# A change to a kernel

A Trainium2 kernel in raw Bass. Each change is traced through the code before it is run; then its result is given, and at the end why.

## The inputs

From the reference program:

~~~python
D_MODEL = 1024
BATCH = 1
SEQ = 256
DEPTH = 2
GRID_W = 64
CTX_LEN = 256
N_MIXERS = 3
N_LAYERS_A = (DEPTH + 2) // N_MIXERS
N_LAYERS_B = (DEPTH + 1) // N_MIXERS
N_LAYERS_C = DEPTH // N_MIXERS
N_MOD = 6
HEAD_DIM = 64
N_HEADS = D_MODEL // (2 * HEAD_DIM)
V_HEAD_DIM = 2 * HEAD_DIM
Q_BLOCK = 128
ROPE_THETA = 10000.0
D_FF = 4 * D_MODEL
HYENA_EMB_DIM = 33
HYENA_FILTER_ORDER = 64
HYENA_SHORT_WIDTH = 3
HYENA_DECAY_TARGET = 1e-2
HYENA_FAST_DECAY_PCT = 0.3
HYENA_SLOW_DECAY_PCT = 1.5
CONV_WIDTH = 31
NORM_EPS = 1e-6
LN_EPS = 1e-5
DEPTH_2 = 1
MIX = D_MODEL // 2
GM_CHUNK = 128
GM_GROUPS = 4
GM_GW = MIX // GM_GROUPS
CONV_WIDTH_2 = 4
LRU_BLOCKS = 8
LRU_BW = MIX // LRU_BLOCKS
LRU_C = 8.0
N_HEADS_2 = 8
HEAD_DIM_2 = MIX // N_HEADS_2
N_KV = 2
HPG = N_HEADS_2 // N_KV
CMP_LEN = 32
CMP_STRIDE = 16
SLC_LEN = 64
SLC_TOPN = 8
WIN = 512
NSA_Q = N_HEADS_2 * HEAD_DIM_2
NSA_KV = N_KV * HEAD_DIM_2
POOL_WINDOWS = (2, 4, 8, 16)
POOL_GROUPS = len(POOL_WINDOWS)
EPS = 1e-6
def setup_inputs(seed=0):
    out = dict(first_inputs(seed))
    for name, value in second_inputs(seed + 1).items():
        if name != "x":
            out[name + "_2"] = value
    return out
def setup_inputs(seed=0):
    import zlib
    import numpy as np
    out = dict(_drawn_inputs(seed))
    spreads = {}
    factors = {'hy_b_short': 2.827,
     'hy_b_out': 29.431,
     'gm_norm_g_2': 32.541,
     'gm_b_2': 27.744,
     'lru_ba_2': 64.0,
     'lru_bx_2': 51.35,
     'cmp_pe_2': 59.614,
     'pool_scale_2': 22.033,
     'router_b_group_2': 56.104,
     'router_b_expert_2': 42.949,
     'final_norm_g_2': 8.366,
     'attn_subln': 3.244,
     'hy_b_in': 4.776,
     'conv_b_2': 6.045,
     'lru_wa_2': 3.603,
     'norm2_g_2': 8.0}
    for name, (base, spread) in spreads.items():
        noise = np.random.default_rng([zlib.crc32(name.encode()), seed]).standard_normal(out[name].shape)
        drawn = base * np.exp(spread * noise) if base else spread * noise
        out[name] = jnp.asarray(drawn.astype(out[name].dtype))
    for name, factor in factors.items():
        out[name] = (out[name] * factor).astype(out[name].dtype)
    return out
~~~

## The kernel

This version passes the check below. Parts that the changes do not touch are left out, as marked.

~~~python
from contextlib import ExitStack
import math
import numpy as np
import concourse.bass as bass
from concourse import mybir
F32 = mybir.dt.float32
F32R = mybir.dt.float32r
ACT = mybir.ActivationFunctionType
ALU = mybir.AluOpType
AX = mybir.AxisListType.X
P = 128
D = 1024
KT = D // P
T = 256
TT = T // P
DFF = 4096
HEADS = 8
RING = 3
CW = 2048
EXPERTS = 16
DENSE = 4
# ... lines 22 to 69 left out
    after = {w: 1 for w in range(12)}
# ... lines 71 to 78 left out
        for _ in range(after.get(w, 0)):
# ... lines 80 to 84 left out
STREAM, AT, MODS = weight_stream()
N_CHUNKS = len(STREAM)
I_QKV, I_AO, I_MLP0, I_HY, I_HO, I_MLP1, I_PROJ, I_BR, I_WO, I_MOE = (AT[w] for w in (0, 12, 16, 48, 60, 64, 96, 112, 136, 140))
# ... lines 88 to 130 left out
def shape_constants():
# ... lines 132 to 141 left out
    first = (p % 32) < 16
# ... lines 143 to 185 left out
def program(nc, A, out):
    n_chunks = N_CHUNKS
    stack = ExitStack()
    sems = {}
    def s(name):
        if name not in sems:
            sems[name] = stack.enter_context(nc.semaphore(name))
        return sems[name]
# ... lines 194 to 204 left out
    def cuts(tag, step):
        n = dict(turns_of[step])[tag]
        return [(c, slice(KT // n * c, KT // n * (c + 1))) for c in range(n)]
    def nth(tag, step, count):
        before = 0
        for t, n in turns_of[step]:
            if t == tag:
                return s(step), before + count
            before += n
        raise KeyError((tag, step))
# ... lines 215 to 239 left out
    def routed(eng, step, n=None):
# ... lines 241 to 258 left out
    with stack:
        def alloc(where, name, shape, dt=F32):
            return where.enter_context(nc.sbuf_tensor(name, [P, *shape], dt))
        raw = alloc(stack, "raw", [RING, CW])
        macc = alloc(stack, "macc", [RING, 256])
        whi = alloc(stack, "whi", [RING, CW], F32R)
        wlo = alloc(stack, "wlo", [RING, CW], F32R)
        h = alloc(stack, "h", [KT, T])
        uhi = alloc(stack, "uhi", [KT, T], F32R)
        ulo = alloc(stack, "ulo", [KT, T], F32R)
        y = alloc(stack, "y", [KT, T])
        with ExitStack() as st:
            sq = alloc(st, "sq", [KT, T])
        slot_out = alloc(stack, "slot_out", [2, D], F32R)
        std = alloc(stack, "std", [T])
        rstd = alloc(stack, "rstd", [T])
        par = alloc(stack, "par", [NPAR])
        con = alloc(stack, "con", [NCONST])
        modv = alloc(stack, "modv", [96, 2])
        coef = alloc(stack, "coef", [10, KT])
        small = alloc(stack, "small", [64])
# ... lines 280 to 285 stand in the diff
            kbuf = alloc(st, "kbuf", [HEADS, 2 * T])
            vbuf = alloc(st, "vbuf", [4, D])
            with ExitStack() as st2:
# ... lines 289 to 338 left out
        with ExitStack() as st:
# ... lines 340 to 345 left out
            wrhi = alloc(st, "wrhi", [KT, 20], F32R)
            wrlo = alloc(st, "wrlo", [KT, 20], F32R)
# ... lines 348 to 359 left out
            first_chunk = st.enter_context(nc.sbuf_tensor("first_chunk", [P, EXPERTS], mybir.dt.int32))
            ranked = alloc(st, "ranked", [4, EXPERTS])
            weigh2 = alloc(st, "weigh2", [TT, ROUTED, 2], F32R)
# ... lines 363 to 369 stand in the diff
            xlo = alloc(st, "xlo", [KT, T], F32R)
        def pcol(name, a=0, k=None):
            c0, n = PCOL[name]
            return par[:, c0 + a:c0 + (a + k if k else n)]
# ... lines 374 to 377 left out
        def over_tiles(x, n):
            return x.unsqueeze(1).to_broadcast([P, n, x.shape[1]])
        def over_cols(x, w):
            return x.unsqueeze(2).to_broadcast([P, x.shape[1], w])
        def f32(x):
            return x.bitcast(F32)
        def mod_scale(layer, part, who):
            return modv[:, layer * 48 + part * 8:layer * 48 + part * 8 + 8, who]
# ... lines 386 to 402 left out
        pair_x = ((xhi, xlo), (uhi, ulo))
# ... lines 404 to 413 left out
        cmp_t = sq[0:NCMP].rearrange("p a c -> p (a c)").rearrange("p (u q) -> p u q", u=16)
        cmp_p = sq[:, 0, 0:2 * HEADS * NCMP].rearrange("p (t h n) -> p t h n", t=TT, h=HEADS)
        nsa_e = mixb[:, 0:4, :].rearrange("p (a b) k -> p a b k", a=2)
        nsa_t = mixb[:, 4:8, :]
        slot_of = {n: MT * b for b, n in enumerate(BRANCH_ORDER)}
        TAPS_BANK = {(0, 0): 2, (0, 1): 4, (1, 0): 4, (1, 1): 6}
        SPEC_BANK = {(0, 0): 6, (0, 1): 2, (1, 0): 6, (1, 1): 4}
        CONV_BANKS = ((2, 3, 4, 5), (6, 7, 0, 1))
        MID = {t: (2 * (t - 9) if t < 15 else t - 3) for t in range(9, 22)}
        END = {**{t: 2 * (t - 9) + 1 for t in range(9, 15)}, 21: 19}
        block = stack.enter_context(nc.Block())
        @block.sync
        def _(sp):
            W = A["weights"]
# ... lines 428 to 449 left out
            for x in range(1, EXPERTS):
                chunk = sp.value_load(first_chunk[0:1, x - 1:x], min_val=I_MOE, max_val=expert_at(EXPERTS - 1))
# ... lines 452 to 458 left out
            for c, part in cuts("final", "normed"):
                sp.wait_ge(*nth("final", "normed", c + 1))
                sp.dma_start(out[:, part, :], y[:, part, :]).then_inc(s("stored"), 16)
            sp.wait_ge(s("stored"), 16 * len(cuts("final", "normed")))
        @block.gpsimd
        def _(pool):
            pool.wait_ge(s("chunk_used"), I_HY)
# ... lines 466 to 480 left out
            pool.wait_ge(s("chunk_used"), I_MOE)
# ... lines 482 to 485 left out
        def _(pe):
            mm = nc.tensor.matmul
            def three(o, w0, w1, x0, x1, first, last, **kw):
                mm(o, w0, x0, start=first, stop=False, **kw)
                mm(o, w1, x0, start=False, stop=False, **kw)
                return mm(o, w0, x1, start=False, stop=last, **kw)
            def three_rows(mm, o, a0, a1, w0, w1, first, last):
                mm(o, a0, w0, start=first, stop=False)
                mm(o, a0, w1, start=False, stop=False)
                return mm(o, a1, w0, start=False, stop=last)
            def idle_work(bank, n):
                for _ in range(n):
                    mm(ps[:, bank, 0:T], ones, ccol("cos"), start=True, stop=True)
            def weights_ready(i, n=None, step=0):
                pe.wait_ge(s("lo_ready"), up(i + 1, n, step))
            def used(ins):
                ins.then_inc(s("chunk_used"), 1)
            def tiles(i, bank_of, xs, kts=8, width=2, cols=T, k0=0, first=True, last=True, x_wait=None, between=None):
                sl = i % RING
                span = P * width
                for m in range(width):
                    for x_i, (x0, x1) in enumerate(xs):
                        o = bank_of(m, x_i)
                        for k in range(kts):
                            if callable(x_wait):
                                if m == 0:
                                    x_wait(k)
                            elif x_wait and m == 0:
                                tag = x_wait[x_i] if len(xs) > 1 else x_wait
                                for c, part in cuts(tag, "lo"):
                                    if part.start == k:
                                        pe.wait_ge(*nth(tag, "lo", c + 1))
                            w = k * span + m * P
                            ins = three(o, whi[:, sl, w:w + P], wlo[:, sl, w:w + P], x0[:, k0 + k, :], x1[:, k0 + k, :],
                                        first and k == 0, last and k == kts - 1)
# ... lines 521 to 526 stand in the diff
                for x0, x1 in xs:
                    for t0 in range(TT):
                        o = out_of(tt)
                        tt += 1
                        for k in range(KT):
                            w0, w1 = (w[:, sl, k * 256:k * 256 + ncols] for w in (whi, wlo))
                            a0, a1 = (x[:, k, t0 * P:(t0 + 1) * P] for x in (x0, x1))
                            mm(o, a0, w0, start=k == 0, stop=False)
                            mm(o, a0, w1, start=False, stop=False)
                            ins = mm(o, a1, w0, start=False, stop=k == KT - 1)
                return ins
            def modulation(i, q, n=None, step=0, turn=0):
# ... lines 539 to 542 left out
                used(ins)
            def sum_part(tag, bank, c, src=sq):
                _, part = cuts(tag, "squares")[c]
                pe.wait_ge(*nth(tag, "squares", c + 1))
                for k in range(part.start, part.stop):
                    ins = mm(ps[:, bank, 0:T], ones, src[:, k, :], start=k == 0, stop=k == KT - 1)
                if part.stop == KT:
                    ins.then_inc(s("sumsq"), 1)
            def sum_squares(tag, bank, src=sq):
                for c, _ in cuts(tag, "squares"):
                    sum_part(tag, bank, c, src)
# ... lines 554 to 599 left out
            def sum_quarters(tag, bank):
# ... lines 601 to 603 left out
                pe.wait_ge(*nth(tag, "squares", 4))
# ... lines 605 to 614 left out
            for i, g, q in items(I_QKV, I_ATT):
# ... lines 616 to 622 left out
                if g < 4:
                    ins = tiles(i, lambda m, x_i: ps[:, b + m, (1 - x_i) * T:(2 - x_i) * T], [lat, con_x],
                                x_wait=("x", "ctx") if g == 0 else None)
# ... lines 626 to 663 left out
            def spread_head_roots():
                pe.wait_ge(s("o_copied"), HEADS)
                pe.wait_ge(s("mod_drained"), mods_before(I_AO) + 1)
                pe.wait_ge(s("o_rstd"), 1)
                for hd in range(HEADS):
                    ins = mm(ps[:, 4 + hd // 2, (hd % 2) * T:(hd % 2 + 1) * T], ident[0:HEADS, hd:hd + 1].to_broadcast([HEADS, P]),
# ... lines 670 to 682 left out
                if u % 2 == 0 and u < 2 * HEADS:
                    modulation(I_ATT + u // 2, MODS.index(I_ATT + u // 2))
            sum_head_squares(6)
# ... lines 686 to 705 stand in the diff
                        if g is None:
                            modulation(i, q, n, len(body), len(body) - slots)
# ... lines 708 to 714 stand in the diff
                    used(tiles(i0 + len(body) * turns + r, lambda m, _: ps[:, r, m * T:(m + 1) * T], [(uhi, ulo)]))
                pe.wait_ge(*mlp_nth(tag, "free", 16 + slots))
                idle_work(6, 5)
                for i, g, q in items(*out_span(layer)):
# ... lines 719 to 727 left out
                    used(tiles(i, lambda m, _: ps[:, 2 * (m0 % 2) + m, 0:T], [(hid_hi, hid_lo)], k0=8 * kg,
                               first=kg == 0, last=kg == 3))
                sum_quarters(tag, 4)
                idle_work(6, 10)
            mlp(0, "mlp0", I_MLP0)
            def turn_v(j):
# ... lines 734 to 738 left out
                for m in range(2):
                    for t0 in range(TT):
                        ins = nc.tensor.transpose(ps[:, 2 + j % 2, (2 * m + t0) * P:(2 * m + t0 + 1) * P],
# ... lines 742 to 753 stand in the diff
                    filter_taps(0, g - 1)
                if g in (4, 5):
                    filter_spec(0, g - 4)
# ... lines 757 to 760 left out
                    turn_v(g - 6)
                if g in (8, 9):
                    filter_spec(1, g - 8)
            pe.wait_ge(s("vtok_stored"), 4)
            for half in range(2):
                pe.wait_ge(s("spec_stored"), 4)
                if half:
                    pe.wait_ge(s("hy_drained"), 12)
                for k in range(4):
                    for t0 in range(TT):
                        ins = mm(ps[:, CONV_BANKS[half][k], :], dft[:, t0, k * P:(k + 1) * P], vtok[:, t0, half * 512:half * 512 + 512],
                                 start=t0 == 0, stop=t0 == 1)
                ins.then_inc(s("vspec"), 1)
            for half in range(2):
                pe.wait_ge(s("yspec_ready"), half + 1)
                for m in range(4):
# ... lines 777 to 783 stand in the diff
            def compress():
                pe.wait_ge(s("blocks_ready"), 1)
                pe.wait_ge(s("cmp_loaded"), 16 * 2)
                for c in range(2):
                    for l in range(CMP_LEN):
                        for g in range(2):
                            a = slice(g * HD, (g + 1) * HD)
# ... lines 791 to 793 left out
            def compress_out():
                pe.wait_ge(s("cmp_gelu"), 1)
                for g in range(2):
                    a = slice(g * HD, (g + 1) * HD)
# ... lines 798 to 802 left out
            def nsa_scores(u):
                j, g, qt = head(u)
                a = slice(g * HD, (g + 1) * HD)
# ... lines 806 to 821 left out
            def nsa_values(u):
# ... lines 823 to 827 left out
                for b in range(2):
                    for k in range(qt + 1):
                        n = b * (qt + 1) + k
                        mm(o, vsw[:, k, b * P + g * HD:b * P + (g + 1) * HD], nsa_t[:, 2 * (u % 2) + n // 2, (n % 2) * P:(n % 2 + 1) * P],
# ... lines 832 to 838 stand in the diff
                    pe.wait_ge(s("proj_drained"), g - 3)
                weights_ready(i)
                if g in (4, 12, 13):
                    ins = by_token(i, lambda tt: ps[:, g % 4, tt * 256:tt * 256 + 256], [u_parts])
# ... lines 843 to 849 stand in the diff
                if g == 4:
                    compress_out()
            def beside(t):
# ... lines 853 to 874 left out
                if t == 6:
                    pe.wait_ge(s("gm_ready"), 1)
                    pe.wait_ge(s("rec_tanh"), 2)
                    for qt in range(2):
                        for g in range(2):
                            a = slice(g * HD, (g + 1) * HD)
# ... lines 881 to 897 left out
            for t in range(24):
# ... lines 899 to 913 left out
                if g < 4:
                    used(tiles(i, lambda m, _: ps[:, 6 + g % 2, m * T:(m + 1) * T], [u_parts], between=mid))
                else:
                    used(tiles(i, lambda m, _: ps[:, 6 + m // 2, (m % 2) * T:(m % 2 + 1) * T], [(yhi, ylo)], kts=MT, width=4, k0=MT * n,
                               between=mid))
                if t in END:
                    attend(END[t])
                beside(t)
            pe.wait_ge(s("nsa_out_hi"), 4)
# ... lines 923 to 938 stand in the diff
                i = expert_at(x) + c
                weights_ready(i)
                used(tiles(i, lambda m, _: ps[:, c, m * T:(m + 1) * T], [u_parts]))
            def dense_down(x, j):
# ... lines 943 to 946 left out
                sl = i % RING
                for m, half in ((0, 0), (2, 0), (0, 1), (1, 0), (1, 1), (2, 1), (3, 0), (3, 1)):
                    pe.wait_ge(s("moe_hid"), 2 * x + half + 1)
                    o = ps[:, 4 + 2 * j + m // 2, (m % 2) * T:(m % 2 + 1) * T]
                    for k in (2 * half, 2 * half + 1):
                        w = k * 512 + m * P
                        ins = three(o, whi[:, sl, w:w + P], wlo[:, sl, w:w + P], ehi[:, k, :], elo[:, k, :], k == 0, k == 3)
                used(ins)
# ... lines 955 to 968 left out
            def spread_row(o, one):
                mm(o, one.to_broadcast([EXPERTS, P]), cbt[0:EXPERTS, 0, :], start=True, stop=False)
                return mm(o, one.to_broadcast([EXPERTS, P]), cbt[0:EXPERTS, 1, :], start=False, stop=True)
# ... lines 972 to 1062 left out
            def slot_rows(r, c):
                i, bank = expert_at(DENSE + r) + c, c // 2
                weights_ready(i)
                sl = i % RING
                o = ps[:, bank, (c % 2) * 256:(c % 2 + 1) * 256]
                x0, x1 = (x[:, :, (r % 2) * P:(r % 2 + 1) * P] for x in pair_x[r // 2 % 2])
# ... lines 1069 to 1088 left out
            def slot_down(r, j):
# ... lines 1090 to 1092 left out
                sl = i % RING
# ... lines 1094 to 1127 left out
        def _(act):
            fn = nc.scalar.activation
            def split(i, n=None, step=0):
                if i >= n_chunks and n is None or i in MODS:
                    return
                sl = i % RING
                if n is None:
                    act.wait_ge(s(f"raw_loaded{raw_slot(i)}"), 16 * raw_loads(i))
                else:
                    act.wait_ge(s(f"raw_loaded{sl}"), up(16 * (i // RING + 1), n, 16 * step // RING))
                if i >= RING:
                    act.wait_ge(s("chunk_used"), up(i - RING + 1, n, step))
                fn(whi[:, sl, :], raw_at(i) if n is None else raw[:, sl, :], ACT.Copy).then_inc(s("hi_ready"), 1)
# ... lines 1141 to 1143 left out
            eps = ccol("eps")
            def squares(tag, src, dst=sq):
                for c, part in cuts(tag, "squares"):
                    fn(dst[:, part, :], src[:, part, :], ACT.Square).then_inc(s("squares"), 1)
            def root_ahead():
                fn(small[:, 60:61], eps, ACT.Sqrt)
            def root(tag, bank):
                act.wait_ge(*nth(tag, "sumsq", 1))
                fn(std[:], ps[:, bank, 0:T], ACT.Sqrt, bias=eps, scale=1.0 / D).then_inc(s("std"), 1)
            def high(tag, src, dst, shift=None):
                for c, part in cuts(tag, "hi"):
                    act.wait_ge(*nth(tag, "normed", c + 1))
                    if shift is None:
                        ins = fn(dst[:, part, :], src[:, part, :], ACT.Copy)
                    else:
                        for k in range(part.start, part.stop):
                            ins = fn(dst[:, k, :], src[:, k, :], ACT.Identity, bias=shift[:, k:k + 1])
                    ins.then_inc(s("hi"), 1)
            def next_squares(tag, prev, dst=sq):
                for c, part in cuts(tag, "squares"):
                    act.wait_ge(*nth(prev, "h", c + 1))
# ... lines 1165 to 1170 stand in the diff
            root("x", 4)
            act.wait_ge(s("ctx_loaded"), 16)
            squares("ctx", ctx, y)
            split(0)
            high("x", y, uhi, mod_scale(0, 0, 0))
            root("ctx", 5)
# ... lines 1177 to 1182 left out
            act.wait_ge(*nth("x", "lo", 4))
# ... lines 1184 to 1186 left out
            for i, g, q in items(I_QKV, I_ATT):
# ... lines 1188 to 1192 left out
                if g < 4:
                    ins = fn(kbuf[:, 2 * g:2 * g + 2, :], ps[:, b:b + 2, :], ACT.Copy)
                elif g < 8:
                    ins = fn(qbuf[:, 2 * (g - 4):2 * (g - 4) + 2, :], ps[:, b, :].rearrange("p (m t) -> p m t", m=2), ACT.Copy)
                else:
                    v0 = (g - 8) * 256
                    ins = fn(vbuf[:, :, v0:v0 + 256], ps[:, b:b + 2, :].rearrange("p b (t c) -> p (b t) c", t=2), ACT.Copy)
# ... lines 1200 to 1203 left out
            def exps(u):
# ... lines 1205 to 1207 left out
                for p in range(2):
                    ins = fn(ebuf[:, u % 2, p, :], ps[:, 2 * (u % 2) + p, :], ACT.Exp, scale=SCALE,
# ... lines 1210 to 1212 left out
            def head_roots():
                act.wait_ge(s("o_sumsq"), 1)
                fn(std[0:HEADS, :], ps[0:HEADS, 0, 0:T], ACT.Sqrt, bias=eps[0:HEADS, :], scale=1.0 / P).then_inc(s("o_std"), 1)
            fn(small[:, 24:26], small[:, 22:24], ACT.Exp).then_inc(s("lam_exps"), 1)
            for u in range(2 * HEADS + 4):
                if u < 2 * HEADS:
                    exps(u)
                if 2 <= u <= 2 * HEADS + 1:
# ... lines 1221 to 1224 left out
                    fn(atb[:, (v // 2) % 2, :, (v % 2) * P:(v % 2 + 1) * P], ps[:, 4 + v % 2, :].rearrange("p (k q) -> p k q", k=4),
                       ACT.Copy).then_inc(s("att_copied"), 1)
                if u % 2 == 0 and u < 2 * HEADS:
                    split(I_ATT + u // 2 + RING)
                if u >= 5 and u % 2:
# ... lines 1230 to 1232 left out
                    fn(obuf[:, hd, :], ps[:, 6, 0:T], ACT.Copy).then_inc(s("o_copied"), 1)
            root_ahead()
            head_roots()
            for c in range(4):
                act.wait_ge(s("o_normed"), c + 1)
                fn(uhi[:, 2 * c:2 * c + 2, :], obuf[:, 2 * c:2 * c + 2, :], ACT.Copy).then_inc(s("o_hi"), 1)
# ... lines 1239 to 1260 left out
            def relu_squared(tag, g, c, n=None, step=0):
# ... lines 1262 to 1267 left out
                fn(dst, r2, ACT.Copy).then_inc(s("mlp_hid_hi"), 1)
# ... lines 1269 to 1304 left out
            def store_spec(half, kind):
                act.wait_ge(s("filter_spec"), 2 * half + kind + 1)
                fn(spec[:, 2 * kind:2 * kind + 2, half * 512:half * 512 + 512],
                   ps[:, SPEC_BANK[half, kind]:SPEC_BANK[half, kind] + 2, :], ACT.Copy).then_inc(s("spec_stored"), 1)
            def turned(j):
                act.wait_ge(s("v_turned"), j + 1)
                fn(vtok[:, :, 2 * j * P:(2 * j + 2) * P].rearrange("p t (m c) -> p m t c", m=2),
                   ps[:, 2 + j % 2, :].rearrange("p (m t c) -> p m t c", m=2, t=TT), ACT.Copy).then_inc(s("vtok_stored"), 1)
# ... lines 1313 to 1315 left out
            act.wait_ge(*nth("hy_in", "lo", 4))
            act.dma_start(y[:].rearrange("p a c -> p (a c)"), A["decay"].rearrange("p t c -> p (t c)")).then_inc(s("decay_loaded"), 16)
            for g in range(12):
# ... lines 1319 to 1323 left out
                first = (16, 8, 0)[g // 4] + 2 * (g % 4)
                for m in range(2):
                    ins = fn(zpad[:, g % 2, m, 1:T + 1], ps[:, g % 2, m * T:(m + 1) * T], ACT.Identity, bias=pcol("hy_b_in", first + m, 1))
                ins.then_inc(s("hy_drained"), 1)
# ... lines 1328 to 1335 left out
            for half in range(2):
                a = slice(4 * half, 4 * half + 4)
                act.wait_ge(*nth("hy", "normed", half + 1))
                fn(uhi[:, a, :], hv[:, a, :], ACT.Copy).then_inc(s("hi"), 1)
# ... lines 1340 to 1346 left out
            def part(name, b, src):
                act.wait_ge(s(name + "_ready"), 1)
                fn(yhi[:, b:b + MT, :], src, ACT.Copy).then_inc(s(name + "_hi"), 1)
# ... lines 1350 to 1353 left out
            fn(lru[:, 1, :], lru[:, 0, :], ACT.Exp, scale=-1.0).then_inc(s("lam_exp"), 1)
            for g in range(16):
# ... lines 1356 to 1362 left out
                elif g == 1:
                    fn(ksw[:], halves(src), ACT.Copy).then_inc(s("proj_drained"), 1)
                elif g in (2, 3):
                    fn(qn[:, a, :], halves(src), ACT.Copy).then_inc(s("proj_drained"), 1)
                elif g == 4:
                    fn(vsw[:], halves(src), ACT.Copy).then_inc(s("proj_drained"), 1)
                elif g == 5:
                    fn(gates[:], halves(src)[:, :, 0:24], ACT.Tanh, scale=0.5).then_inc(s("proj_drained"), 1)
                elif g in (6, 7):
                    fn(rec[:, a, 3:3 + T], halves(src), ACT.Copy).then_inc(s("proj_drained"), 1)
                elif g in (8, 9):
                    fn(gate[:, a, :], halves(src), ACT.Gelu_apprx_tanh).then_inc(s("proj_drained"), 1)
                elif g in (10, 11):
                    fn(xd[:, a, 16:16 + T], halves(src), ACT.Copy).then_inc(s("proj_drained"), 1)
# ... lines 1377 to 1385 left out
                if g == 5:
                    act.wait_ge(s("cmp_out"), 1)
                    fn(kc[:, 0:NCMP], ps[:, 5, 0:NCMP], ACT.Copy)
                    fn(vc[0:NCMP, :].rearrange("p (g d) -> p g d", g=2), ps[0:NCMP, 6:8, 0:HD], ACT.Copy).then_inc(s("cmp_stored"), 1)
# ... lines 1390 to 1393 left out
            fn(sm[:, 2:4], sm[:, 0:2], ACT.Sqrt, bias=eps, scale=1.0 / MIX).then_inc(s("v_std"), 1)
            def beside(t):
# ... lines 1396 to 1408 left out
                if t == 3:
# ... lines 1410 to 1412 left out
                    fn(mixb[:, 0:4, :], mixb[:, 0:4, :], ACT.Exp, scale=-1.0).then_inc(s("decay_ready"), 1)
# ... lines 1414 to 1418 left out
                if t == 6:
                    act.wait_ge(s("cmp_shifted"), 1)
                    fn(cmp_p, cmp_p, ACT.Exp, scale=SCALE).then_inc(s("cmp_exp"), 1)
                if t == 8:
                    act.wait_ge(s("cmp_turned"), 1)
                    fn(cmp_t, ps[0:NCMP, 0:4, :].rearrange("p b (u q) -> p (b u) q", u=4), ACT.Copy).then_inc(s("cmp_t_ready"), 1)
            def attend(u):
                if u < 16:
# ... lines 1427 to 1430 left out
                    for b in range(2):
                        w = 4 * (u % 2) + b
                        ins = fn(nsa_e[:, u % 2, b, 0:(qt + 1) * P], ps[:, u % 2, b * T:b * T + (qt + 1) * P], ACT.Exp, scale=SCALE,
                                 bias=sm[:, 8 + w:9 + w], accum_out=sm[:, 16 + w:17 + w])
                    ins.then_inc(s("nsa_exps"), 1)
                if 2 <= u <= 17:
# ... lines 1437 to 1441 left out
                    fn(nsa_t[:, 2 * (v % 2):2 * (v % 2) + n // 2, :].rearrange("p a c -> p (a c)"), ps[:, 2 + v % 2, 0:n * P], ACT.Copy)\
                        .then_inc(s("nsa_copied"), 1)
                if u >= 7 and (u - 3) % 4 == 0 or u == 19:
                    j = (u - 3) // 4 - 1
                    act.wait_ge(s("nsa_out"), 4 * j + 4)
                    fn(yhi[:, slot_of[2] + j, :], ps[:, 4 + j % 2, 0:T], ACT.Copy).then_inc(s("nsa_out_hi"), 1)
            for t in range(24):
# ... lines 1449 to 1453 left out
                if g < 4:
                    if n:
                        act.wait_ge(s("gated_free"), 2 * n - 1 + g // 2)
                    fn(gated[:, 2 * g:2 * g + 2, :], halves(ps[:, 6 + g % 2, :]), ACT.Tanh, scale=0.5).then_inc(s("mg_tanh"), 1)
# ... lines 1458 to 1464 left out
            for c, part in cuts("merged", "hi"):
                act.wait_ge(*nth("merged", "normed", c // 2 + 1))
                fn(uhi[:, part, :], y[:, part, :], ACT.Copy, scale=0.5).then_inc(s("hi"), 1)
            for g in range(4):
                product(I_WO + g)
                if g:
                    split(I_WO + g - 1 + RING)
# ... lines 1472 to 1480 stand in the diff
            fn(ro[:, 2], ro[:, 1], ACT.Exp).then_inc(s("group_exp"), 1)
            act.wait_ge(s("top_gap"), 1)
            fn(ro[:, 12, :, 0:1], ro[:, 11, :, 0:1], ACT.Exp).then_inc(s("top_exp"), 1)
# ... lines 1484 to 1488 left out
            def expert_high(x, j):
                act.wait_ge(s("moe_weighted"), 2 * x + j + 1)
                fn(ehi[:, 2 * j:2 * j + 2, :], hmid[:, 2 * j:2 * j + 2, :], ACT.Copy).then_inc(s("moe_hi"), 1)
            def gathered_high(p, c):
                act.wait_ge(s("gathered"), 4 * p + c + 1)
                fn(pair_x[p % 2][0][:, 2 * c:2 * c + 2, :], halves(ps[:, piece_bank(p, c), :]), ACT.Copy).then_inc(s("x_hi"), 1)
            for x in range(DENSE):
# ... lines 1496 to 1498 left out
                if x == 0:
                    fn(pick[0:EXPERTS, :], ident[0:EXPERTS, 0:EXPERTS], ACT.Copy)
                    act.wait_ge(*routed("pe", "combine_turned"))
                    fn(cbt[0:EXPERTS, 0, :], ps[0:EXPERTS, 5, 0:T], ACT.Copy).then_inc(s("routed_by_act"), 1)
                silu(x, 1)
                split(c0 + 1 + RING)
                if x == 0:
                    act.wait_ge(*routed("pe", "places_turned"))
                    fn(placet[0:EXPERTS, :], ps[0:EXPERTS, 5, T:2 * T], ACT.Copy).then_inc(s("routed_by_act"), 1)
                split(c0 + 2 + RING)
                if x == 0:
                    act.wait_ge(*routed("pe", "dense_spread"))
                    fn(comb[:, 0, :], ps[:, 5, 0:T], ACT.Copy)
                    fn(comb[:, 1:3, :], halves(ps[:, 7, :]), ACT.Copy).then_inc(s("routed_by_act"), 1)
                for j in range(2):
                    expert_high(x, j)
# ... lines 1515 to 1521 stand in the diff
                    for b in range(4):
                        act.wait_ge(*routed("pe", "inputs_turned", b))
                        fn(utok_hi[:, b // 2, (b % 2) * 512:(b % 2 + 1) * 512], ps[:, b, :], ACT.Copy).then_inc(s("routed_by_act"), 1)
# ... lines 1525 to 1529 left out
            for r in range(ROUTED):
# ... lines 1531 to 1538 left out
                fn(slot_hi, ps[:, 2, :].rearrange("p (f s) -> p f s", f=4), ACT.Copy).then_inc(s("moe_hi"), 1)
# ... lines 1540 to 1543 left out
                for j in range(2):
                    product(c0 + 4 + j)
                    fn(slot_y[0][:, 512 * j:512 * j + 512], ps[:, 2 + j, :], ACT.Copy).then_inc(s("y_hi"), 1)
# ... lines 1547 to 1549 left out
            root("final", 0)
        @block.vector
        def _(dve):
            tt, ts, stt = nc.vector.tensor_tensor, nc.vector.tensor_scalar, nc.vector.scalar_tensor_tensor
            chain = Chain(dve, "dve_chain")
            def split(i, n=None, step=0):
                if i >= n_chunks and n is None:
                    return
                sl = i % RING
                if i in MODS:
                    weigh(i, n, step)
                    return
                dve.wait_ge(s("hi_ready"), up(weights_up_to(i), n, weights_up_to(i + step) - weights_up_to(i)))
                tt(wlo[:, sl, :], raw_at(i) if n is None else raw[:, sl, :], f32(whi[:, sl, :]), ALU.subtract).then_inc(s("lo_ready"), 1)
            def weigh(i, n, step):
                sl = i % RING
                dve.wait_ge(s(f"raw_loaded{sl}"), up(16 * (i // RING + 1), n, 16 * step // RING))
# ... lines 1567 to 1588 left out
            def low(tag, src, hi, lo, shift=None):
                for c, part in cuts(tag, "lo"):
                    dve.wait_ge(*nth(tag, "hi", c + 1))
# ... lines 1592 to 1596 left out
                    ins.then_inc(s("lo"), 1)
            def prenorm(tag, src, dst, gain):
                if tag != "x":
                    dve.wait_ge(*nth(tag, "std", 1))
                    chain(nc.vector.reciprocal(rstd[:], std[:]))
                for c, part in cuts(tag, "normed"):
                    for k in range(part.start, part.stop):
                        ins = stt(dst[:, k, :], src[:, k, :], gain[:, k:k + 1], rstd[:], ALU.mult, ALU.mult)
                    ins.then_inc(s("normed"), 1)
            def add_quarter(tag, c):
                if c:
                    dve.wait_ge(*nth(tag, "squares", c + 1))
# ... lines 1609 to 1611 left out
            def postnorm(tag, slot):
                dve.wait_ge(*nth(tag, "std", 1))
                chain(nc.vector.reciprocal(rstd[:], std[:]))
                marks = []
                def add(c, part):
                    dve.wait_ge(chain.sem, marks[c])
                    tt(h[:, part, :], h[:, part, :], y[:, part, :], ALU.add).then_inc(s("h"), 1)
# ... lines 1619 to 1632 left out
            for j in range(4):
# ... lines 1634 to 1644 left out
                if j == 2:
                    dve.wait_ge(*nth("x", "std", 1))
# ... lines 1647 to 1649 left out
            tt(modv[:, 0:START_TILES, :], ps[:, 7, 0:2 * START_TILES].rearrange("p (m w) -> p m w", m=START_TILES),
               over_cols(pcol("b_mod", 0, START_TILES), 2), ALU.add).then_inc(s("mod_drained"), 1)
# ... lines 1652 to 1654 left out
            dve.wait_ge(*nth("ctx", "sumsq", 1))
# ... lines 1656 to 1712 left out
            chain(ts(small[:, 27:28], pcol("subln"), 1.0 - LAM_INIT, None, ALU.mult))
# ... lines 1714 to 1721 left out
            modulated(I_AO)
            gate_of(2, pcol("mix_post", 0, 8), 0, 2)
            scale_of(3, pcol("mlp_pre", 0, 8), 0, 4)
            dve.wait_ge(s("o_std"), 1)
            nc.vector.reciprocal(rstd[0:HEADS, :], std[0:HEADS, :]).then_inc(s("o_rstd"), 1)
            def normed_heads(c):
                a = slice(2 * c, 2 * c + 2)
# ... lines 1729 to 1731 left out
            def low_heads(c):
                a = slice(2 * c, 2 * c + 2)
                dve.wait_ge(s("o_hi"), c + 1)
                tt(ulo[:, a, :], obuf[:, a, :], f32(uhi[:, a, :]), ALU.subtract).then_inc(s("o_lo"), 1)
# ... lines 1736 to 1738 left out
                    low_heads(c - 1)
            low_heads(3)
            for g in range(3):
# ... lines 1742 to 1759 stand in the diff
                    for i, g, q in body:
                        if g is not None:
                            low_squared(tag, g, g, n, slots)
# ... lines 1763 to 1766 left out
                for r in range(rest):
                    low_squared(tag, r, slots * turns + r)
                    split(i0 + len(body) * turns + r + RING)
# ... lines 1770 to 1778 left out
                gate_of(4, pcol("mlp_post", 8 * layer, 8), layer, 5)
                postnorm(tag, 4)
                split(last_out(layer) + RING)
                late.extend(range(last_out(layer) + 1, out_span(layer)[1]))
            mlp(0, "mlp0", I_MLP0)
            def short_conv(g):
                first = (16, 8, 0)[g // 4] + 2 * (g % 4)
                a = slice(2 * (g % 4), 2 * (g % 4) + 2)
                dst = (hv[:, a, :], hx1[:], hx0[:, a, :])[g // 4]
                dve.wait_ge(s("hy_drained"), g + 1)
                if 5 <= g <= 7:
                    dve.wait_ge(s("v_ready"), g - 4)
                for m in range(2):
                    ins = ts(dst[:, m, :], zpad[:, g % 2, m, 0:T], pcol("hy_w_short", first + m, 1), pcol("hy_b_short", first + m, 1),
                             ALU.mult, ALU.add)
                chain(ins)
                for tap in (1, 2):
                    for m in range(2):
                        ins = stt(dst[:, m, :], zpad[:, g % 2, m, tap:T + tap], pcol("hy_w_short", 24 * tap + first + m, 1), dst[:, m, :],
# ... lines 1798 to 1848 left out
            for half in range(2):
                for m in range(4):
# ... lines 1851 to 1853 left out
                    ins.then_inc(s("conv_taken"), 1)
                dve.wait_ge(s("conv_taken"), 4 * half + 4)
# ... lines 1856 to 2038 left out
            for t in range(24):
# ... lines 2040 to 2043 left out
                if g >= 4:
                    a = slice(4 * (g - 4), 4 * (g - 4) + 4)
# ... lines 2046 to 2063 left out
            for c, part in cuts("merged", "lo"):
                dve.wait_ge(*nth("merged", "hi", c + 1))
                stt(ulo[:, part, :], y[:, part, :], 0.5, f32(uhi[:, part, :]), ALU.mult, ALU.subtract).then_inc(s("lo"), 1)
            split(I_WO + RING - 1)
            for g in range(4):
                dve.wait_ge(s("chunk_used"), I_WO + g + 1)
                a = slice(2 * g, 2 * g + 2)
                ins = tt(h[:, a, :], h[:, a, :], halves(ps[:, g, :]), ALU.add)
                ins.then_inc(s("h"), 1)
# ... lines 2073 to 2081 stand in the diff
                return ro[:, k, :, 0:n]
            def wide(x, n=4):
                return x.to_broadcast([P, TT, n])
            def first_of(dst, src, top, tmp, tmp_top):
                chain(tt(row(tmp), src, wide(top), ALU.is_equal))
                chain(tt(row(tmp), row(tmp), order4[:].unsqueeze(1).to_broadcast([P, TT, 4]), ALU.mult))
# ... lines 2088 to 2090 left out
            chain(tt(lg[:], ps[:, 4, 0:64].rearrange("p (t c) -> p t c", t=2)[:, :, 0:20], rb[:].unsqueeze(1).to_broadcast([P, TT, 20]), ALU.add))
# ... lines 2092 to 2152 left out
            def tokens_of_slots(b, bank):
                dve.wait_ge(*routed("pe", "places_spread", b))
                ts(selt[:, 2 * b:2 * b + 2, :], halves(ps[:, bank, :]), mcol("own"), None, ALU.is_equal).then_inc(s("routed_by_dve"), 1)
            def gathered_low(p, c):
                dve.wait_ge(s("x_hi"), 4 * p + c + 1)
                a = slice(2 * c, 2 * c + 2)
                hi, lo = pair_x[p % 2]
                tt(lo[:, a, :], halves(ps[:, piece_bank(p, c), :]), f32(hi[:, a, :]), ALU.subtract).then_inc(s("x_lo"), 1)
# ... lines 2161 to 2234 left out
def laid_out(x):
# ... lines 2236 to 2238 left out
    for i, (name, lead, r0, rows, cols) in enumerate(STREAM):
        m = a[name][lead]
        lo, n = cols[0], len(cols)
# ... lines 2242 to 2280 left out
    aps = {n: nc.dram_tensor(n + "_in", v.shape, mybir.dt.from_np(v.dtype), kind="ExternalInput").ap()
           for n, v in arrays.items()}
# ... lines 2283 to 2287 left out
~~~

## The check

Each version is built for the chip and then run in the instruction-level simulator with its race detector on. The run must end, and the outputs must be finite and agree with the reference within bounds. A version can fail by a data race, a semaphore race, a deadlock, NaN or inf, wrong values, a read of memory that it has not written, or a refusal by the build. The simulator fills memory that was never written with NaN and refuses most reads of bytes that still belong to an earlier tile.

## Change 1, to the kernel above

~~~diff
--- before.py
+++ after.py
@@ -280,6 +280,7 @@
         cvec = alloc(stack, "cvec", [KT, 2])
         csil = alloc(stack, "csil", [KT, 2])
         hdn = alloc(stack, "hdn", [T])
+        zero = alloc(stack, "zero", [1], F32R)
         ps = stack.enter_context(nc.psum_tensor("ps", [P, 8, 512], F32))
         with ExitStack() as st:
             qbuf = alloc(st, "qbuf", [HEADS, T])
@@ -363,7 +364,6 @@
             slot_w = alloc(st, "slot_w", [ROUTED])
             utok_hi = alloc(st, "utok_hi", [TT, D], F32R)
             utok_lo = alloc(st, "utok_lo", [TT, D], F32R)
-            zero = alloc(st, "zero", [1], F32R)
             sel = alloc(st, "sel", [TT, ROUTED, P], F32R)
             selt = alloc(st, "selt", [ROUTED, T], F32R)
             xhi = alloc(st, "xhi", [KT, T], F32R)
@@ -521,6 +521,29 @@
                     if between and m == width // 2 - 1:
                         between()
                 return ins
+            def by_parts(step, tag, k):
+                for c, part in cuts(tag, step):
+                    if part.start == k:
+                        pe.wait_ge(*nth(tag, step, c + 1))
+            def open_bank(o, w):
+                mm(o, w, zero[:].to_broadcast([P, o.shape[1]]), start=True, stop=False)
+            def tiles_hi_first(i, bank, x0, x1, hi_part, lo_part):
+                sl = i % RING
+                o = [ps[:, bank, m * T:(m + 1) * T] for m in range(2)]
+                wk = lambda w, k, m: w[:, sl, k * 256 + m * P:k * 256 + (m + 1) * P]
+                open_bank(ps[:, bank, :], wk(whi, 0, 0))
+                for k in range(KT):
+                    hi_part(k)
+                    for m in range(2):
+                        mm(o[m], wk(whi, k, m), x0[:, k, :], start=False, stop=False)
+                        mm(o[m], wk(wlo, k, m), x0[:, k, :], start=False, stop=False)
+                for k in range(KT):
+                    lo_part(k)
+                    for m in range(2):
+                        ins = mm(o[m], wk(whi, k, m), x1[:, k, :], start=False, stop=k == KT - 1 and m == 1)
+                return ins
+            def stage_first(i, bank, tag):
+                return tiles_hi_first(i, bank, uhi, ulo, lambda k: by_parts("hi", tag, k), lambda k: by_parts("lo", tag, k))
             def by_token(i, out_of, xs, ncols=256):
                 sl = i % RING
                 tt = 0
@@ -686,20 +709,22 @@
             sum_head_squares(7).then_inc(s("o_sumsq"), 1)
             idle_work(3, 8)
             spread_head_roots()
-            def head_parts(k):
-                if k % 2 == 0:
-                    pe.wait_ge(s("o_lo"), k // 2 + 1)
-            def out_rows(tag, i0, xs=(uhi, ulo), x_wait=None):
+            def head_parts(step):
+                def wait(k):
+                    if k % 2 == 0:
+                        pe.wait_ge(s(step), k // 2 + 1)
+                return wait
+            def out_rows(tag, i0, first):
                 for g in range(4):
                     weights_ready(i0 + g)
-                    used(tiles(i0 + g, lambda m, _: ps[:, g, m * T:(m + 1) * T], [xs], x_wait=x_wait if g == 0 else None))
+                    used(tiles(i0 + g, lambda m, _: ps[:, g, m * T:(m + 1) * T], [(uhi, ulo)]) if g else first(i0))
                 sum_quarters(tag, 4)
-            idle_work(3, 6)
-            out_rows("post0", I_AO, x_wait=head_parts)
+            idle_work(3, 4)
+            out_rows("post0", I_AO, lambda i: tiles_hi_first(i, 0, uhi, ulo, head_parts("o_hi"), head_parts("o_lo")))
             idle_work(6, 10)
             def mlp(layer, tag, i0):
                 sum_squares(tag + "_in", 5)
-                idle_work(6, 13)
+                idle_work(6, 9)
                 slots, turns, rest, body = mlp_plan(layer)
                 with pe.Fori(0, turns) as n:
                     for i, g, q in body:
@@ -708,7 +733,7 @@
                             continue
                         pe.wait_ge(*mlp_nth(tag, "free", up(g + 1, n, slots)))
                         weights_ready(i, n, len(body))
-                        used(tiles(i, lambda m, _: ps[:, g, m * T:(m + 1) * T], [(uhi, ulo)], x_wait=tag + "_in" if g == 0 else None))
+                        used(tiles(i, lambda m, _: ps[:, g, m * T:(m + 1) * T], [(uhi, ulo)]) if g else stage_first(i, g, tag + "_in"))
                 for r in range(rest):
                     pe.wait_ge(*mlp_nth(tag, "free", slots * turns + r + 1))
                     weights_ready(i0 + len(body) * turns + r)
@@ -742,12 +767,12 @@
                                                   hv[:, 2 * j + m, t0 * P:(t0 + 1) * P], ident)
                 ins.then_inc(s("v_turned"), 1)
             sum_squares("hy_in", 5)
-            idle_work(6, 13)
+            idle_work(6, 9)
             for g in range(12):
                 if g >= 2:
                     pe.wait_ge(s("hy_drained"), g - 1)
                 weights_ready(I_HY + g)
-                used(tiles(I_HY + g, lambda m, _: ps[:, g % 2, m * T:(m + 1) * T], [(uhi, ulo)], x_wait="hy_in" if g == 0 else None))
+                used(tiles(I_HY + g, lambda m, _: ps[:, g % 2, m * T:(m + 1) * T], [(uhi, ulo)]) if g else stage_first(I_HY, 0, "hy_in"))
                 if g == 0:
                     pe.wait_ge(s("mod_drained"), mods_before(I_HY) + 1)
                 if g in (1, 2):
@@ -777,7 +802,7 @@
                     for k in range(4):
                         ins = mm(ps[:, CONV_BANKS[half][m], 0:T], yspec[:, half, k, m * P:(m + 1) * P], idft[:, k, :], start=k == 0, stop=k == 3)
                     ins.then_inc(s("conv"), 1)
-            out_rows("post1", I_HO, x_wait="hy")
+            out_rows("post1", I_HO, lambda i: stage_first(i, 0, "hy"))
             idle_work(6, 13)
             mlp(1, "mlp1", I_MLP1)
             u_parts = (uhi, ulo)
@@ -832,7 +857,7 @@
                            start=n == 0, stop=False)
                 mm(o, vc[0:NCMP, g * HD:(g + 1) * HD], cmp_t[:, qt * 8 + g * 4 + j, :], start=False, stop=True).then_inc(s("nsa_out"), 1)
             sum_squares("mix_in", 5)
-            idle_work(6, 12)
+            idle_work(6, 9)
             for g in range(16):
                 i = I_PROJ + g
                 if g >= 4:
@@ -843,7 +868,7 @@
                 elif g == 5:
                     ins = by_token(i, lambda tt: ps[:, g % 4, tt * 256:tt * 256 + 24], [u_parts], 24)
                 else:
-                    ins = tiles(i, lambda m, _: ps[:, g % 4, m * T:(m + 1) * T], [u_parts], x_wait="mix_in" if g == 0 else None)
+                    ins = tiles(i, lambda m, _: ps[:, g % 4, m * T:(m + 1) * T], [u_parts]) if g else stage_first(i, 0, "mix_in")
                 used(ins)
                 if g == 2:
                     compress()
@@ -923,16 +948,22 @@
             idle_work(3, 16)
             for g in range(4):
                 weights_ready(I_WO + g)
-                used(tiles(I_WO + g, lambda m, _: ps[:, g, m * T:(m + 1) * T], [u_parts], x_wait="merged" if g == 0 else None))
+                used(tiles(I_WO + g, lambda m, _: ps[:, g, m * T:(m + 1) * T], [u_parts]) if g else stage_first(I_WO, 0, "merged"))
             idle_work(6, 3)
             sum_quarters("moe_in", 5)
-            idle_work(6, 14)
-            pe.wait_ge(*nth("moe_in", "lo", 4))
+            idle_work(6, 11)
             pe.wait_ge(s("router_lo"), 1)
-            for t0 in range(TT):
+            open_bank(ps[:, 4, 0:64], whi[:, I_MOE % RING, 0:P])
+            for part in ("hi", "lo"):
                 for k in range(KT):
-                    a0, a1 = (x[:, k, t0 * P:(t0 + 1) * P] for x in u_parts)
-                    ins = three_rows(mm, ps[:, 4, t0 * 32:t0 * 32 + 20], a0, a1, wrhi[:, k, :], wrlo[:, k, :], k == 0, k == KT - 1)
+                    by_parts(part, "moe_in", k)
+                    for t0 in range(TT):
+                        o, a = ps[:, 4, t0 * 32:t0 * 32 + 20], slice(t0 * P, (t0 + 1) * P)
+                        if part == "hi":
+                            mm(o, uhi[:, k, a], wrhi[:, k, :], start=False, stop=False)
+                            mm(o, uhi[:, k, a], wrlo[:, k, :], start=False, stop=False)
+                        else:
+                            ins = mm(o, ulo[:, k, a], wrhi[:, k, :], start=False, stop=k == KT - 1 and t0 == 1)
             ins.then_inc(s("router"), 1)
             pe.wait_ge(*nth("mixed", "h", 4))
             def dense_rows(x, c):
@@ -1165,6 +1196,7 @@
                     fn(dst[:, part, :], h[:, part, :], ACT.Square).then_inc(s("squares"), 1)
             act.wait_ge(s("small_loaded"), 16 * 4)
             fn(csil[:], cvec[:], ACT.Tanh, scale=0.5).then_inc(s("c_tanh"), 1)
+            fn(zero[:], eps, ACT.Copy, scale=0.0)
             act.wait_ge(s("x_loaded"), 16)
             act.wait_ge(s("lam_sums"), 1)
             squares("x", h)
@@ -1472,9 +1504,9 @@
                 part = cuts("moe_in", "squares")[g][1]
                 act.wait_ge(*nth("mixed", "h", g + 1))
                 fn(sq[:, part, :], h[:, part, :], ACT.Square).then_inc(s("squares"), 1)
-            root("moe_in", 5)
             act.wait_ge(s("router_loaded"), 64)
             fn(wrhi[:], wr[:], ACT.Copy).then_inc(s("router_hi"), 1)
+            root("moe_in", 5)
             high("moe_in", y, uhi)
             split(I_WO + 3 + RING)
             act.wait_ge(s("group_shifted"), 1)
@@ -1515,7 +1547,6 @@
                 split(c0 + 3 + RING)
                 if x == 0:
                     act.wait_ge(*routed("dve", "ranked_copied"))
-                    fn(zero[:], eps, ACT.Copy, scale=0.0)
                     fn(weigh2[:, :, :, 0], ranked[:, 2:4, DENSE - 1:EXPERTS - 1], ACT.Copy).then_inc(s("routed_by_act"), 1)
                 split(c0 + 4 + RING)
                 if x == 1:
@@ -1742,18 +1773,20 @@
                 split(I_AO + g + RING)
                 add_quarter("post0", g)
             postnorm("post0", 2)
-            split(I_AO + 3 + RING)
             def low_squared(tag, g, c, n=None, step=0):
                 dve.wait_ge(*mlp_nth(tag, "hid_hi", up(c + 1, n, step)))
                 r2 = sq[:, 2 * g:2 * g + 2, :]
                 a = slice(2 * c, 2 * c + 2) if n is None else bass.ds(n * (2 * step) + 2 * c, 2)
                 tt(hid_lo[:, a, :], r2, f32(hid_hi[:, a, :]), ALU.subtract).then_inc(s("mlp_hidden"), 1)
-            late = []
+            late = [I_AO + 3]
             def mlp(layer, tag, i0):
                 prenorm(tag + "_in", h, y, coef[:, 3])
                 low(tag + "_in", y, uhi, ulo, mod_scale(layer, 3, 0))
                 slots, turns, rest, body = mlp_plan(layer)
                 dve.drain().then_inc(s("mlp_hidden"), slots)
+                for i in late:
+                    split(i + RING)
+                late.clear()
                 with dve.Fori(0, turns) as n:
                     mods = len(body) - slots
                     chain.enter(n, mods * (KT - 1))
@@ -2073,9 +2106,9 @@
                 if g < 3:
                     split(I_WO + g + RING)
                     add_quarter("moe_in", g)
-            prenorm("moe_in", h, y, pcol("norm2"))
             dve.wait_ge(s("router_hi"), 1)
             tt(wrlo[:], wr[:], f32(wrhi[:]), ALU.subtract).then_inc(s("router_lo"), 1)
+            prenorm("moe_in", h, y, pcol("norm2"))
             low("moe_in", y, uhi, ulo)
             split(I_WO + 3 + RING)
             def row(k, n=4):
~~~

### Trace

1. The hunks, in order.
- 280 and 363: `zero` [P,1] F32R moves from the last phase's stack to the outer stack.
- 521: adds `by_parts`, `open_bank`, `tiles_hi_first` and `stage_first`. A zero matmul with start=True opens a bank, the hi products accumulate, then the lo products. They wait on `hi` and `lo`.
- 686: `head_parts` takes a step name. `out_rows` takes `first`, which uses bank 0 for g=0. Idle counts change.
- 708, 742, 777, 832 with 843, and 923: the g=0 product of mlp, hy_in, post1, mix_in and merged becomes `stage_first`, always in bank 0.
- 923 also: the router is hi first in bank 4, columns 0:64, opened with `whi[:, I_MOE % RING, 0:P]`. The up-front wait on moe_in `lo` 4 goes.
- 1165 and 1515: ACT writes `zero` near its start instead of beside `weigh2`.
- 1472 and 2073: the `wrhi` copy goes before `root`, and `wrlo` before `prenorm`.
- 1742: `split(I_AO + 3 + RING)` goes through `late`, after the drain in `mlp`.

2. Is `zero` written before its first read, and is it legal? `fn(zero[:], eps, ACT.Copy, scale=0.0)` follows `act.wait_ge(s("small_loaded"), 16 * 4)`. Later ACT instructions increment `squares`, and PE waits on those long before `I_AO`. ACT is a strict FIFO. The operand is a [P,1] column broadcast to 512 moving columns of an F32R tile, and the output is one 2 KiB bank. The name is no longer in the overlaid phase, so no other phase's buffer takes those bytes.

3. Does the accumulation hold? `open_bank(ps[:, bank, :], wk(whi, 0, 0))` sets the bits of all 512 columns and writes 0 times finite weights. Each later product has start=False and adds: for k=0, m=0 and m=1 go to columns 0:256 and 256:512, and likewise for k=3 and k=7. Only the last product has stop=True. The Trainium skill's PSUM page says `last_mm` has no observable effect and that `first_mm` clears the whole bank, so one opening for both halves avoids the second half clearing the first's bits. The sums agree with the old three products.

4. Are the `hi` waits met? `by_parts("hi", tag, k)` waits at each part start. For hy, ACT increments `hi` once per half, `a = slice(4 * half, 4 * half + 4)`. The table `turns_of` is in left-out lines, but later tags' counts need that entry. For heads, `o_hi` reaches 1, 2, 3, 4 and the waits at k=0, 2, 4, 6 ask for these. `lo` is waited on before each `x1` read. These reads are ordered.

5. A different question: `open_bank` stands before `hi_part(0)`. The old `tiles` called its `x_wait` at k=0 before the first write of the bank. The new first write follows only `weights_ready`. Each user needs its bank 0 readers ordered by something else.

6. post0. Bank 0 held the head sums, read by `head_roots` on ACT. PE waits `o_rstd` in `spread_head_roots`, and DVE increments that after `o_std`. The earlier scores are read by ACT before that point. Closed.

7. mlp. PE waits `mlp_nth(tag, "free", ...)` before the product, and the first increment comes from `act.drain()`, after `high`. Later turns wait for slot 0's release. Closed. hy_in and mix_in: `sum_squares` waits on ACT squares, which follow the `h` additions of the preceding postnorm, so the previous output banks have been consumed. merged: PE waits `nsa_out_hi` 4, after the attention chain. The remaining lines there are left out.

8. post1. The conv matmuls before it use `CONV_BANKS = ((2, 3, 4, 5), (6, 7, 0, 1))`. For half 1 the outputs are bank 6, 7, 0, 1 for m = 0, 1, 2, 3, columns 0:T. Each m ends with `ins.then_inc(s("conv"), 1)`, so bank 0 is complete at conv = 7 and bank 1 at conv = 8. DVE takes them in its `for half ... for m` loop, which increments `conv_taken`; the m=2 read of half 1 makes the seventh. After that loop it goes on to the values that become hy's `normed`, `hi` and `lo`.

9. What does PE wait on between `conv` 8 and the write of bank 0? The next line is `out_rows("post1", I_HO, lambda i: stage_first(i, 0, "hy"))`. At g=0 it runs `weights_ready(I_HO)`, then `first(i0)`, whose first instruction is `open_bank(ps[:, 0, :], ...)`. The waits on `hi` come after that instruction. PE does not wait on `conv_taken` in the printed lines. Both conv halves are issued after `yspec_ready`, so that wait precedes the very matmuls in question.

10. Could `weights_ready(I_HO)` order it? It waits for `lo_ready` of chunk I_HO = I_HY + 12. Its ring slot was freed by chunk I_HY + 9, used in the hyena input loop, well before the convolution. The DVE line that splits it is left out, but the pattern `split(first + g + RING)` puts it at g=9 of that loop. A lo split of weights is in any case no release of bank 0. Unless that hidden split stood after the seventh take, nothing orders it.

11. The old wait did order it. The old `x_wait="hy"` held the first write to bank 0 until `lo` part 0 of hy, a DVE increment from the stage that consumes the conv outputs. The change moves the write ahead of it. PE issues conv m=3 and then the zero matmul at once, while DVE still has bank 0, and perhaps banks 6 and 7, to read. The zero matmul writes columns 0:512 of bank 0, so it overlaps DVE's 0:256 read, with same-bank access of two engines. The read could also take zeros.

12. Router. `open_bank(ps[:, 4, 0:64], ...)` reads whi slot I_MOE % RING without `weights_ready`. ACT writes that slot at g=2 with `split(I_WO + g - 1 + RING)`, before its `router_hi`; DVE raises `router_lo` after that, and PE waits for it. The next overwrite needs chunk I_MOE used. Ordered.

13. The reordering of `root` and `wrhi`. ACT's router copy needs only `router_loaded`, which depends on no later PE work in the printed lines. DVE's `wrlo` needs only `router_hi`. `std` still follows the squares. No cycle. `wrhi` is written after `h` 4, hence after all WO products.

14. `late`. `split(I_AO + 6)` on DVE now comes after the drain; PE needs that chunk only past the slots that earlier splits prepared, and the drain does not need it. Lo splits stay in chunk order. Whether `late` is empty again by `mlp(1)` rests on left-out lines.

15. Weighed: the only open fault is bank 0 in post1, met on ordinary timing as PE runs straight from conv into the zero matmul while DVE's read has no edge to it. A race detector should report it before values are compared. The forecast is a data race on PSUM bank 0.

Verdict before the run: it fails with a data race (chance of passing: 7 in 100).

### Result

The version failed with a data race.

~~~text
PsumBankConflict: PSUM bank conflict (core 0): DVE READ(ps) and the earlier PE WRITE(ps) both use PSUM bank 0, partitions 0-31, and nothing orders them: the earlier instruction is PE instruction #3779 and engine DVE is only synchronized with PE instructions through #3764.
Prior Instruction I-4514 :  PE Matmult out=[dt.float32@ps_set:[[4096, 128], [1, 256]]] in=[dt.float32r@uhi_set+512:[[2048, 128], [1, 256]], dt.float32r@wlo_set+512:[[6144, 128], [1, 128]]] start_tensor_calc=False stop_tensor_calc=False tile_size=(128, 128) tile_position=(0, 0) 
Current Instruction I-15430 : DVE TensorScalarPtr wait:S[conv]>=7 out=[dt.float32@hv_set+1536:[[2048, 128], [1, 256]]] in=[dt.float32@hv_set+1536:[[2048, 128], [1, 256]], dt.float32@par_set+287:[[361, 128], [1, 1]], dt.float32@ps_set:[[4096, 128], [1, 256]]] op0=AluOpType.mult reverse0=False op1=AluOpType.add reverse1=False apply_transpose=False is_tensor_scalar_addr=False is_scalar_tensor_tensor=True is_tensor_tensor_scan=False negate_second_output=False  update:S[conv_taken]++1
~~~

## Trying a fix

Steps 9 and 11 found this. `S[conv]>=7` with `hv_set+1536` is the seventh take, from bank 0. PE #3764 ends that convolution; #3779, the k=2 `wlo` product, already follows `open_bank`. PE must wait until the takes are done; `hi` part 0 needs only half 0.

~~~diff
--- before.py
+++ after.py
@@ -803,4 +803,5 @@
                         ins = mm(ps[:, CONV_BANKS[half][m], 0:T], yspec[:, half, k, m * P:(m + 1) * P], idft[:, k, :], start=k == 0, stop=k == 3)
                     ins.then_inc(s("conv"), 1)
+            pe.wait_ge(s("conv_taken"), 8)
             out_rows("post1", I_HO, lambda i: stage_first(i, 0, "hy"))
             idle_work(6, 13)
~~~

Two halves of four takes give `conv_taken` 8, so every DVE read of banks 0 and 1 precedes the opening. The takes need only convolutions that PE has already issued, so no cycle shows, and no later increment is printed. No space is added. The remaining risk is a fault hidden behind this one, in the opening of bank 0 for merged, in the router or in `late`, where lines are left out. Chance of passing: 85 in 100.

The patched version passed the check.

The run confirms that the wait closes the race and shows no second fault; the patched version was not run on a chip. It cures the fault, though 7 would cover bank 0. It gives up overlap of half 0's hi products with half 1's takes. "`hi` part 0 needs only half 0" and the forecast's "The takes need only convolutions" both lean on left-out lines. No other hunk was tested alone.

## Why change 1 failed

The rule, from the message and the PSUM page of the Trainium skill, is that two engines need an ordering per bank and quadrant. The operand waits ask when `uhi` is written, not whether bank 0 has been read. Before the change, `x_wait="hy"` held the first write for `lo`; the lines that put `lo` behind the takes are left out. A chip could be harmed: collision error, or the value overwritten before it is read.

The trace in hindsight. Steps 8, 9 and 11 decided it: bank 0 is read at conv 7 and PE has no edge to that take. The last sentence of step 8 is false for the first `normed`: `dve.wait_ge(s("conv_taken"), 4 * half + 4)` stands inside the half loop, and the named write, which follows the first `hi`, had no order with the seventh take, so the first `normed` cannot stand behind the takes of both halves. What the trace left thin is why the `hi` waits fail: steps 5 and 9 stress that the opener precedes them, yet the named write is already past the first of them. Moving the opener behind `hi_part(0)` would therefore not have been enough. The result bears out step 10, that `weights_ready(I_HO)` gives no order. Steps 4, 7, 10 and 14 leaned on left-out lines, and step 11's account of the old `lo` wait does too. The router, `zero` and `late` changes get no failure here; the patched version keeps them.

To carry over. When a change swaps or drops a wait that stood before a product's first write, such as `lo` for `hi` here, check for each PSUM bank and quadrant written that the product is still ordered after every other engine's use of the earlier contents, not just after the operand's writer.
